# A change to a kernel

A Trainium2 kernel in raw Bass. Each change is traced through the code before it is run; then its result is given, and at the end why.

## The inputs

From the reference program:

~~~python
D_MODEL = 1024
BATCH = 1
SEQ = 512
DEPTH = 1
RET_HEADS = 8
RET_DK = 64
RET_DV = 128
RET_CHUNK = 128
DIFF_HEADS = 8
DIFF_DK = 64
DIFF_DV = 2 * DIFF_DK
Q_BLOCK = 128
EPS = 1e-6
RET_QK = RET_HEADS * RET_DK
RET_V = RET_HEADS * RET_DV
DIFF_QK = DIFF_HEADS * 2 * DIFF_DK
DIFF_V = DIFF_HEADS * DIFF_DV
IN_SPLITS = (RET_QK, RET_QK, RET_V, RET_V, DIFF_QK, DIFF_QK, DIFF_V, DIFF_V, D_MODEL, D_MODEL)
N_IN = 2 * RET_QK + 2 * RET_V + 2 * DIFF_QK + 2 * DIFF_V + 2 * D_MODEL
D_MIX = D_MODEL
A_HEAD_DIM = 64
A_HEADS = (D_MIX // 2) // A_HEAD_DIM
A_WIDTH = A_HEADS * A_HEAD_DIM
DILATED_PATTERNS = ((128, 1), (512, 4), (2048, 16))
BLOCK = 128
B_HEADS = 8
QK_NOPE_DIM = 64
QK_ROPE_DIM = 32
V_HEAD_DIM = (D_MIX - A_WIDTH) // B_HEADS
B_WIDTH = B_HEADS * V_HEAD_DIM
Q_LORA_RANK = 256
KV_LORA_RANK = 128
ROPE_THETA = 10000.0
REL_BUCKETS = 32
REL_MAX_DISTANCE = 2048
IN_COLS = sum(IN_SPLITS_2)
_drawn_inputs = setup_inputs
def setup_inputs(seed=0):
    out = dict(first_inputs(seed))
    for name, value in second_inputs(seed + 1).items():
        if name != "x":
            out[name + "_2"] = value
    return out
def setup_inputs(seed=0):
    import zlib
    import numpy as np
    out = dict(_drawn_inputs(seed))
    spreads = {}
    factors = {'norm_g': 3.206,
     'ret_norm_g': 8.0,
     'diff_q_norm_g': 8.0,
     'diff_k_norm_g': 8.0,
     'diff_lq1': 200.0,
     'diff_lk1': 53.648,
     'diff_lq2': 8.0,
     'diff_lk2': 8.0,
     'diff_sub_norm_g': 8.0,
     'rel_bias_2': 8.0,
     'norm_gain_2': 6.105,
     'a_q_gain_2': 8.0,
     'a_k_gain_2': 8.0,
     'q_c_gain_2': 8.0,
     'kv_c_gain_2': 8.0,
     'qn_gain_2': 8.0,
     'qr_gain_2': 8.0,
     'kn_gain_2': 8.0,
     'kr_gain_2': 8.0}
    for name, (base, spread) in spreads.items():
        noise = np.random.default_rng([zlib.crc32(name.encode()), seed]).standard_normal(out[name].shape)
        drawn = base * np.exp(spread * noise) if base else spread * noise
        out[name] = __import__('jax').numpy.asarray(drawn.astype(out[name].dtype))
    for name, factor in factors.items():
        out[name] = (out[name] * factor).astype(out[name].dtype)
    return out
~~~

## The kernel

This version passes the check below. Parts that the changes do not touch are left out, as marked.

~~~python
from contextlib import ExitStack
import numpy as np
import concourse.bass as bass
from concourse import mybir
F32 = mybir.dt.float32
F32R = mybir.dt.float32r
I32 = mybir.dt.int32
ALU = mybir.AluOpType
ACT = mybir.ActivationFunctionType
AX = mybir.AxisListType
P = 128
S = 512
D = 1024
TT = S // P
KD = D // P
# ... lines 16 to 21 left out
QL, KVL, ROPE, NOPE = 256, 128, 32, 64
# ... lines 23 to 25 left out
RAW_SLOTS, CHUNK = 2, 2
SPLIT_SLOTS = 4
NCOL = 44
# ... lines 29 to 33 left out
def plan():
    g = []
    g += [("w_in", 512 * i, 512, KD, "copy", 512 * i) for i in range(4)]
    g += [("w_in", 7168 + 512 * i, 512, KD, "tanh", 512 * i) for i in range(2)]
    g += [("w_in", 2048 + 512 * i, 512, KD, "gate", 512 * i) for i in range(2)]
    g += [("ret_w_o", 512 * i, 512, KD, "mix", 512 * i) for i in range(2)]
    for i in range(2):
        g += [("w_in", 3072 + 1024 * j + 512 * i, 512, KD, "copy", 1024 * j + 512 * i) for j in range(3)]
        g += [("w_in", 6144 + 512 * i, 512, KD, "gate_d", 512 * i)]
    g += [("w_in", 8192 + 512 * i, 512, KD, "tanh", 512 * i) for i in range(2)]
# ... lines 44 to 53 left out
GROUPS = plan()
NG = len(GROUPS)
NK = [g[3] for g in GROUPS]
SLAB0 = [sum(NK[:i]) for i in range(NG)]
GROUP_OF = [g for g in range(NG) for _ in range(NK[g])]
CHUNKS = [(g, k, min(CHUNK, NK[g] - k)) for g in range(NG) for k in range(0, NK[g], CHUNK)]
CHUNK_OF = [c for c, (_, _, n) in enumerate(CHUNKS) for _ in range(n)]
CHUNK_START = [SLAB0[g] + k for g, k, _ in CHUNKS]
BY_ACT = [g[4] in ("copy", "copykv", "tanh") for g in GROUPS]
G_RET_OUT, G_DIFF_OUT, G_OUT, G_LAYER2, G_UQ, G_UKV, G_OUT2 = 8, 20, 22, 24, 27, 29, 34
# ... lines 64 to 72 stand in the diff
def diff_due(v):
    if v < DIFF_FIRST:
        return 0
# ... lines 76 to 92 left out
def in_steps(g):
    return in_diff(g) or in_heads(g)
# ... lines 95 to 107 left out
NORMED_INPUT = [g[0] in ("w_in", "w_in_2") for g in GROUPS]
def shape_constants():
    f = np.float32
    lg = np.log1p(-np.exp2(f(-5.0) - np.arange(RH, dtype=f))).astype(f)
    pos = np.arange(P, dtype=f)
    rel = pos[None, :] - pos[:, None]
    decay_t = np.where(rel[None] >= 0, np.exp(np.maximum(rel, 0)[None] * lg[:, None, None]), 0).astype(f)
    k_decay = np.exp((P - 1.0 - pos)[:, None] * lg[None]).astype(f)
    q_decay = np.exp((pos + 1.0)[:, None] * lg[None]).astype(f)
    chunk = np.exp(P * lg).astype(f)
# ... lines 118 to 124 left out
    bucket = np.where(dd < 16, dd, np.minimum(large, 31))
    count = sum(((dd % r == 0) & (dd // r <= w // r)).astype(int) for w, r in ((128, 1), (512, 4), (2048, 16)))
    valid = (d >= 0) & (count > 0)
    onehot = ((bucket[None] == np.arange(32)[:, None]) & valid[None]).astype(f)
    logc = np.where(valid, np.log(np.maximum(count, 1)), MASKED).astype(f)
    inv_freq = (10000.0 ** (-np.arange(0, ROPE, 2, dtype=np.float64) / ROPE)).astype(f)
    small = np.concatenate([k_decay, q_decay, chunk_cols, np.tile(inv_freq[None], (P, 1))], 1).astype(f)
    return {
        "c_ident": np.eye(P, dtype=f),
        "c_decay": np.ascontiguousarray(decay_t.transpose(1, 0, 2)).reshape(P, RH * P),
        "c_small": np.ascontiguousarray(small),
        "c_alibi": alibi, "c_causal": causal, "c_onehot": onehot,
        "c_logc": np.tile(logc[None], (H, 1)).astype(f),
    }
def build(nc, a):
    with ExitStack() as ctx:
        def sb(name, shape, dt, scope=ctx):
            return scope.enter_context(nc.sbuf_tensor(name, shape, dt))
        def sem(name):
            return ctx.enter_context(nc.semaphore(name))
# ... lines 145 to 149 left out
        x_sb = sb("x_sb", [P, TT, D], F32)
        hT_hi = sb("hT_hi", [P, KD, S], F32R)
        hT_lo = sb("hT_lo", [P, KD, S], F32R)
        raw = sb("raw", [P, RAW_SLOTS, CHUNK, 512], F32)
# ... lines 154 to 163 left out
            z_ret = sb("z_ret", [P, TT, 2048], F32, scope)
        sb("z_place", [P, TT, 3072], F32)
        with ExitStack() as scope:
# ... lines 167 to 172 stand in the diff
        with ExitStack() as scope:
            cT_hi = sb("cT_hi", [P, 3, S], F32R, scope)
            cT_lo = sb("cT_lo", [P, 3, S], F32R, scope)
# ... lines 176 to 182 left out
        tmp = sb("tmp", [P, 2, 512], F32)
        ident = sb("ident", [P, P], F32)
        cols_in = sb("cols_in", [P, NCOL], F32)
        cols = sb("cols", [P, NCOL], F32)
# ... lines 187 to 206 left out
        probs = sgd_sb[:, :, :].rearrange("p t d -> p (t d)").rearrange("p (n j s) -> p n j s", n=4, j=2)
        onehot = prob[0:32, 0, :, :].rearrange("p a b -> p (a b)")[:, 0:640]
        logc = prob[0:H, 1, :, :].rearrange("p a b -> p (a b)")[:, 0:640]
        bias_row = tmp[0:H, :, :].rearrange("p a b -> p (a b)")[:, 0:640]
        bias_dram = nc.dram_tensor("bias_dram", [H, 640], F32)
        Z = [ctx.enter_context(nc.psum_tensor(f"Z{i}", [P, 512], F32)) for i in range(4)]
        A = [ctx.enter_context(nc.psum_tensor(f"A{i}", [P, 512], F32)) for i in range(4)]
        kdec_c, qdec_c, chunk_c, freq_c = small[:, 0:8], small[:, 8:16], small[:, 16:20], small[:, 20:36]
        rms_ready, rms_mm, rms_in_row = sem("rms_ready"), sem("rms_mm"), sem("rms_in_row")
# ... lines 216 to 223 stand in the diff
        raw_ready = [sem("raw_ready0"), sem("raw_ready1")]
        hi_ready, lo_ready, slab_used, z_ready = sem("hi_ready"), sem("lo_ready"), sem("slab_used"), sem("z_ready")
        z_by_act, z_by_dve, th_ready, th_used = sem("z_by_act"), sem("z_by_dve"), sem("th_ready"), sem("th_used")
        t_ready, t_hi, t_lo = sem("t_ready"), sem("t_hi"), sem("t_lo")
        sq_ready, sq_used, src_ready = sem("sq_ready"), sem("sq_used"), sem("src_ready")
        acc_ready = sem("acc_ready")
        cols_ready, lam_dots, lam_exps, lam_ready = sem("cols_ready"), sem("lam_dots"), sem("lam_exps"), sem("lam_ready")
        row_mm, row_ready, o_normed = sem("row_mm"), sem("row_ready"), sem("o_normed")
        gated, head_normed = sem("gated"), sem("head_normed")
        r_t, r_turned, r_s, r_u, r_i, r_x = (sem(n) for n in ("r_t", "r_turned", "r_s", "r_u", "r_i", "r_x"))
        r_kf, r_pf, r_sf = sem("r_kf"), sem("r_pf"), sem("r_sf")
        r_xe, r_o, q_zeros, q_latent = sem("r_xe"), sem("r_o"), sem("q_zeros"), sem("q_latent")
        qk_t, qk_out, bias_r = sem("qk_t"), sem("qk_out"), sem("bias_r")
        s_mm, s_max, s_exp, s_comb = sem("s_mm"), sem("s_max"), sem("s_exp"), sem("s_comb")
        s_inv, s_scaled = sem("s_inv"), sem("s_scaled")
        gd_tanh, o_squared = sem("gd_tanh"), sem("o_squared")
        p_t, p_out, o_mm, o_out = sem("p_t"), sem("p_out"), sem("o_mm"), sem("o_out")
        trig_in, trig, latent = sem("trig_in"), sem("trig"), sem("latent")
        dve_chain, pool_chain = sem("dve_chain"), sem("pool_chain")
# ... lines 243 to 249 left out
        def slab_freed(eng, s):
            g = GROUP_OF[s]
            if s == SLAB0[g] + NK[g] - 1:
# ... lines 253 to 256 left out
        def tanh_of(g):
            return sgd_sb if g > G_DIFF else sg_sb
        def diff_qk_bank(w, i):
            return A[2] if w else A[2 + i]
        def diff_probs(j, n, w):
            return x_sb[:, n % 4, 512 * j:512 * j + w]
# ... lines 263 to 271 left out
        turn_dst = {"h": (hT_hi, hT_lo), "o": (oT_hi, oT_lo)}
        turn_src = {"x": x_sb, "o": o_sb, "m": m_sb}
        def turn_gain(g, k):
            c = TURNED[g][2]
            return cols[:, 41:42] if c == 41 else cols[:, c + k:c + k + 1]
# ... lines 277 to 298 left out
        def pair_split(p):
            return (cT_hi[:, p, :], cT_lo[:, p, :]) if p < 3 else (hT_hi[:, p, :], hT_lo[:, p, :])
        block = ctx.enter_context(nc.Block())
        @block.sync
        def _(sp):
            def chunk(c):
                g, k, n = CHUNKS[c]
                name, col, width = GROUPS[g][0:3]
                if c >= RAW_SLOTS:
# ... lines 308 to 332 stand in the diff
                    sp.dma_start(bias_dram[:, :], bias_row).then_inc(row_out, 16)
                    sp.wait_ge(row_out, 16)
                if g == G_DIFF_OUT + 1 and k == 0:
                    sp.wait_ge(p_t, 4 * H)
                    sp.wait_ge(s_comb, 4 * H)
                    for t in range(TT):
                        sp.dma_start(x_sb[:, t, :], a["x"][0, P * t:P * (t + 1), :]).then_inc(x_again, 16)
                if g == G_LAYER2 and k == 0:
                    sp.wait_ge(bias_r, H)
                    sp.dma_start(dist[:, :], a["c_causal"]).then_inc(causal_in, 16)
                for p, at in enumerate(((G_LAYER2 + 1, 0), (G_LAYER2 + 1, 0), (G_GATES, 4), (G_GATES + 1, 0))):
                    if (g, k) == at:
                        if p < 2:
                            sp.wait_ge(s_max, 8 * H)
                            sp.wait_ge(rms_ready, 2)
                        else:
                            sp.wait_ge(h_max, 8 * (p - 1))
                        for j in range(2):
# ... lines 351 to 353 left out
                            sp.dma_start(head_bias(slot), shifted).then_inc(dil_in[slot], 16)
                chunk(c)
            for i in range(2):
                for t in range(TT):
                    sp.wait_ge(z_by_dve, dve_evacs[NG - 2 + i] + t + 1)
                    sp.dma_start(a["out"][0, P * t:P * (t + 1), 512 * i:512 * i + 512],
                                 x_sb[:, t, 512 * i:512 * i + 512]).then_inc(out_done, 16)
            sp.wait_ge(out_done, 16 * 2 * TT)
        @block.scalar
        def _(act):
            count = {"t": 0, "th": 0, "acc": 0}
# ... lines 365 to 371 stand in the diff
                         raw[:, c % RAW_SLOTS, s - CHUNK_START[c], 0:width]).then_inc(hi_ready, 1)
            def take(g, t):
                _, _, width, _, kind, arg = GROUPS[g]
                if kind != "gateT":
                    act.wait_ge(z_ready, 4 * g + t + 1)
                if kind == "copy":
                    if g == G_RET_OUT + 2 and t == 0:
                        act.wait_ge(z_by_dve, dve_evacs[G_RET_OUT + 2])
                    if NORMED_INPUT[g]:
                        layer = int(g >= G_LAYER2)
                        act.wait_ge(rms_ready, layer + 1)
                        act.activation((z_ret if g < G_RET else z_sb)[:, t, arg:arg + width], Z[t][:, 0:width], ACT.Copy,
                                       scale=rms[:, layer, 0, t:t + 1]).then_inc(z_by_act, 1)
                    else:
                        act.copy(z_sb[:, t, arg:arg + width], Z[t][:, 0:width]).then_inc(z_by_act, 1)
                elif kind == "copykv":
                    act.copy(m_sb[:, t, arg:arg + width], Z[t][:, 0:width]).then_inc(z_by_act, 1)
                elif kind == "tanh":
                    act.activation(tanh_of(g)[:, t, arg:arg + width], Z[t][:, :], ACT.Tanh,
                                   scale=rms[:, 0, 1, t:t + 1]).then_inc(z_by_act, 1)
                elif kind == "gate_d":
                    if t >= 2:
                        act.wait_ge(z_by_dve, dve_evacs[g] + t - 1)
                    elif g == G_DIFF:
# ... lines 396 to 398 left out
                    act.activation(tmp[:, t % 2, :], Z[t][:, :], ACT.Tanh,
                                   scale=rms[:, 0, 1, t:t + 1]).then_inc(gd_tanh, 1)
                elif kind in ("gate", "gateT"):
                    if count["th"] >= 2:
                        act.wait_ge(th_used, count["th"] - 1)
                    if kind == "gateT":
                        act.wait_ge(z_by_dve, dve_evacs[g] + t + 1)
                        act.activation(tmp[:, t % 2, :], gateT[:, arg // P + t, :], ACT.Tanh,
                                       scale=0.5).then_inc(th_ready, 1)
                    else:
                        act.activation(tmp[:, t % 2, :], Z[t][:, :], ACT.Tanh,
                                       scale=rms[:, 0, 1, t:t + 1]).then_inc(th_ready, 1)
                    count["th"] += 1
            def turned(dst, gain):
# ... lines 413 to 423 stand in the diff
            def retention(stage):
                def turned_q(p):
                    act.wait_ge(r_t, turn_job("q", p) + 1)
                    for hh in range(2):
                        rows = slice(RDK * hh, RDK * (hh + 1))
                        last = act.copy(ret_queries(p)[rows, hh, :], A[2][rows, :])
                    last.then_inc(r_turned, 1)
                def turned_k(p):
                    act.wait_ge(r_t, turn_job("k", p) + 1)
                    act.activation(kT[:, p % 2, :], A[2][:, :], ACT.Copy, scale=RDK ** -0.5).then_inc(r_turned, 1)
# ... lines 434 to 452 left out
            def diff_queries(w):
                act.wait_ge(qk_t, 2 * w + 1)
                act.activation(qT[:, w % 2, :], diff_qk_bank(w, 0)[:, :], ACT.Copy,
                               scale=cols[:, 35:36]).then_inc(qk_out, 1)
            def diff_keys(w):
                act.wait_ge(qk_t, 2 * w + 2)
                act.activation(kT[:, w % 2, :], diff_qk_bank(w, 1)[:, :], ACT.Copy,
                               scale=cols[:, 36:37]).then_inc(qk_out, 1)
# ... lines 461 to 482 left out
            def heads_turned(p, c):
# ... lines 484 to 487 left out
                act.activation((kT if c % 2 else qT)[0:K, slot, :], bank[0:K, :], ACT.Copy, scale=gain).then_inc(h_qk, 1)
            def heads():
                N = 4 * H
                def pair_raw(p):
                    act.wait_ge(h_o, 4 * p + 4)
                    act.copy(o_raw(p), A[3][:, :]).then_inc(pair_out, 1)
# ... lines 494 to 499 left out
                def exps(n, j):
                    w = P * (n % 4 + 1)
                    act.wait_ge(h_max, 2 * n + j + 1)
                    act.activation(probs[:, n % 4, j, 0:w], probs[:, n % 4, j, 0:w], ACT.Exp, bias=nmax[:, j, n:n + 1],
                                   scale=-1.0, accum_out=rsum[:, n, j:j + 1]).then_inc(h_exp, 1)
# ... lines 505 to 522 left out
            def heads_slot(g, k, steps):
                v = TT * (KD * (g - G_VALUES) + k)
                hi(SLAB0[g] + k + 3)
# ... lines 526 to 528 left out
                for t in range(TT):
                    for _ in range(heads_due(v + t) - heads_due(v + t - 1)):
# ... lines 531 to 533 left out
            def diff_slot(g, k, steps):
                s, v = SLAB0[g] + k, TT * (KD * (g - G_DIFF0) + k)
                hi(s + 3)
# ... lines 537 to 539 left out
                if g + 1 in EARLY and k >= 4:
                    turned(turn_dst[TURNED[g + 1][1]][0][:, k - 4, :], turn_gain(g + 1, k - 4))
                for t in range(TT):
                    for _ in range(diff_due(v + t) - diff_due(v + t - 1)):
# ... lines 544 to 557 stand in the diff
                        take(g - 1, t)
                    if n > 2:
                        hi(SLAB0[g] + 2)
# ... lines 561 to 573 left out
                if g:
                    if g - 1 == G_LAT:
                        act.wait_ge(z_by_act, act_evacs[g])
                        for t in range(TT):
                            for i, (c0, c1) in enumerate(((0, 256), (256, 384), (384, 416))):
                                act.activation(tmp[:, 0, 0:c1 - c0], z_sb[:, t, Z_CQ + c0:Z_CQ + c1], ACT.Square,
# ... lines 580 to 584 left out
                    if g - 1 == G_CT:
                        for k in range(3):
                            turned(cT_hi[:, k, :], cols[:, 32 + k:33 + k])
                        act.wait_ge(rms_mm, 1)
# ... lines 589 to 605 stand in the diff
                        retention(k // 2 - 1)
                    if g + 1 in EARLY and k >= 4:
                        turned(turn_dst[TURNED[g + 1][1]][0][:, k - 4, :], turn_gain(g + 1, k - 4))
                    if g in TURNED and k < 7:
                        turned(dst[:, k + 1, :], turn_gain(g, k + 1))
        @block.gpsimd
        def _(pool):
# ... lines 613 to 618 left out
            def lo(s):
# ... lines 620 to 622 left out
                pool.tensor_tensor(w_lo[:, s % SPLIT_SLOTS, 0:width],
                                   raw[:, c % RAW_SLOTS, s - CHUNK_START[c], 0:width],
                                   w_hi[:, s % SPLIT_SLOTS, 0:width], ALU.subtract).then_inc(lo_ready, 1)
            def square(src, width, buf=bias):
# ... lines 627 to 630 left out
                if len(src.shape) == 3:
                    dst = dst.rearrange("p (t e) -> p t e", t=src.shape[1])
                pool.tensor_tensor(dst, src, src, ALU.mult).then_inc(sq_ready, 1)
                count["sq"] += 1
            def retention(stage):
                def decayed_keys(p):
                    if p >= 2:
                        pool.wait_ge(r_u, p - 1)
                    for hh in range(2):
                        h = 2 * p + hh
                        last = pool.tensor_scalar(kd_f[:, p % 2, :, RDK * hh:RDK * (hh + 1)],
                                                  z_ret[:, 0:3, 512 + RDK * h:512 + RDK * (h + 1)],
# ... lines 643 to 648 stand in the diff
                    decayed_keys(1)
                for p in range(1, RH // 2 + 1) if stage == KD else ():
                    if p + 1 < RH // 2:
# ... lines 652 to 656 left out
            def latent_square(q):
# ... lines 658 to 662 left out
                else:
                    t, half = divmod(i, 2)
                    square(z_sb[:, t, Z_QLAT + 384 * half:Z_QLAT + 384 * (half + 1)], 384, squares_2)
            def latent_queries(step):
# ... lines 667 to 669 left out
                half = ROPE // 2
                t1, t2 = rope[:, :, :, 0:half], rope[:, :, :, half:ROPE]
                spare = m_sb[:, :, :].rearrange("p t (h e) -> p t h e", h=H)
                a1, a2 = spare[:, :, :, 0:half], spare[:, :, :, half:ROPE]
                sin = sin_k.unsqueeze(2).broadcast_to([P, TT, H, half])
                cos = cos_k.unsqueeze(2).broadcast_to([P, TT, H, half])
                t = step % TT
                if step < 3 * TT:
                    if step < TT:
                        q, f = q4[:, t, :, 0:NOPE], rstd[:, 8 * t:8 * t + 8].unsqueeze(2).broadcast_to([P, H, NOPE])
                    elif step < 2 * TT:
# ... lines 681 to 685 left out
                out, x, y, op = ((a1, t1, sin, ALU.mult), (a2, t2, sin, ALU.mult), (t1, t1, cos, ALU.mult),
                                 (t2, t2, cos, ALU.mult), (t1, t1, a2, ALU.subtract), (t2, t2, a1, ALU.add))[step - 3 * TT]
# ... lines 688 to 714 left out
            def heads():
                N = 4 * H
                def scale(n, j):
# ... lines 718 to 729 left out
                def low(n):
                    if n in SPLIT_STEP:
# ... lines 732 to 734 left out
                        pool.tensor_tensor(lo_, o_raw(p), hi_, ALU.subtract).then_inc(pair_lo, 1)
# ... lines 736 to 775 left out
            for g in range(NG + 1):
# ... lines 777 to 795 left out
                for k in range(3, n):
                    lo(SLAB0[g] + k)
                    if g == G_RET and k < KD - 1:
                        retention(k)
                    if g and g - 1 in HEAD_NORM and k < 7:
                        c0, t = HEAD_NORM[g - 1], k - 3
                        pool.wait_ge(z_by_act, act_evacs[g - 1] + t + 1)
                        square(z_sb[:, t, c0:c0 + 512], 512, squares_2 if g >= G_LAYER2 else bias)
        @block.vector
        def _(dve):
# ... lines 806 to 828 left out
                    dve.engine_nop().then_inc(latent, 1)
            def turned(dst_lo, dst_hi, gain):
                dve.wait_ge(t_hi, count["t"] + 1)
# ... lines 832 to 837 stand in the diff
                                       ALU.mult, ALU.add))
                rsqrt(TT)
                link(dve.tensor_copy(rms[:, layer, 0, :], rstd[:, 0:TT]))
                dve.tensor_scalar(rms[:, layer, 1, :], rstd[:, 0:TT], 0.5, None, ALU.mult).then_inc(rms_ready, 1)
# ... lines 842 to 860 left out
            def head_norm(c0, squares):
                for t in range(TT):
                    head_sums(t, squares)
                for _ in head_scale(c0):
                    pass
            def take(g, t):
                _, _, width, _, kind, arg = GROUPS[g]
# ... lines 868 to 870 left out
                if kind == "gate_d":
                    dve.wait_ge(gd_tanh, arg // 512 * TT + t + 1)
                    if g == G_DIFF and t == 0:
                        dve.wait_ge(t_lo, TURN0[G_RET_OUT] + KD)
                    dve.scalar_tensor_tensor(o_sb[:, t, arg:arg + 512], tmp[:, t % 2, :], 1.0, zt, ALU.add,
# ... lines 876 to 892 left out
                elif kind == "mixadd":
# ... lines 894 to 897 left out
                    dve.tensor_tensor(m, m, tmp[:, t % 2, :], ALU.add).then_inc(gated, 1)
# ... lines 899 to 947 left out
            def retention():
                def states(p):
# ... lines 950 to 952 left out
                    for c in range(3):
                        src = (A[3], A[3], A[2])[c]
# ... lines 955 to 999 left out
            def diff():
                N = 4 * H
                for n in range(N + 4):
# ... lines 1003 to 1016 left out
                    if 0 <= n - LAG < N:
# ... lines 1018 to 1022 left out
                        dve.tensor_copy(pT[:, 0, m % 2, 0:wm], A[2][:, 0:wm]).then_inc(p_out, 1)
# ... lines 1024 to 1060 left out
            def heads():
# ... lines 1062 to 1076 left out
                def turned_probs(m, j):
# ... lines 1078 to 1081 left out
                    dve.tensor_copy(pT[:, m % 2, j, 0:w], A[2][:, 0:w]).then_inc(h_pt_out, 1)
# ... lines 1083 to 1116 left out
            def rotate(view, heads, cos, sin, scr):
                half = ROPE // 2
# ... lines 1119 to 1130 left out
            def latent_start():
# ... lines 1132 to 1162 left out
                rotate(k_rope.unsqueeze(2), 1, cos_k, sin_k, tmp)
# ... lines 1164 to 1175 left out
            def latent_norms():
# ... lines 1177 to 1185 left out
                    link(dve.tensor_copy(k4[:, t, :, NOPE:MLA_K],
                                         k_rope[:, t, :].unsqueeze(1).broadcast_to([P, H, ROPE])))
                    yield
# ... lines 1189 to 1195 stand in the diff
            link(dve.tensor_scalar(cols[:, 37:38], cols_in[:, 37:38], DK ** -0.5, None, ALU.mult))
            link(dve.tensor_scalar(cols[:, 39:40], cols_in[:, 39:40], MLA_K ** -0.5, None, ALU.mult))
            dve.engine_nop().then_inc(cols_ready, 1)
# ... lines 1199 to 1203 left out
            for g in range(NG):
                if in_diff(g):
                    for k in range(KD):
                        diff_slot(g, k, steps, norms)
                    continue
                if in_heads(g):
# ... lines 1210 to 1221 stand in the diff
                        turned(d_lo[:, k, :], d_hi[:, k, :], turn_gain(g + 1, k))
# ... lines 1223 to 1228 stand in the diff
                                                      ALU.mult, ALU.add, lam[:, i:i + 1]))
                    dve.engine_nop().then_inc(lam_dots, 1)
                    for part in (ret_queries(0), ret_queries(1)):
# ... lines 1232 to 1238 left out
                    link(dve.tensor_tensor(bias_row[:, 0:512], A[0][0:H, :], logc[:, 0:512], ALU.add))
                    dve.tensor_tensor(bias_row[:, 512:640], A[1][0:H, 0:128], logc[:, 512:640],
                                      ALU.add).then_inc(row_ready, 1)
                if g == G_RET:
                    dve.wait_ge(lam_exps, 1)
                    link(dve.tensor_tensor(lam[:, 1:2], lam[:, 3:4], lam[:, 2:3], ALU.subtract))
# ... lines 1245 to 1249 left out
                if g == G_CT:
                    for k in range(3):
                        turned(cT_lo[:, k, :], cT_hi[:, k, :], cols[:, 32 + k:33 + k])
                if g in HEAD_NORM:
                    head_norm(HEAD_NORM[g], squares_2 if g >= G_LAYER2 else bias)
        @block.tensor
        def _(pe):
# ... lines 1257 to 1261 left out
            def turn(src, k):
                q = count["t"]
                if q >= 4:
                    pe.wait_ge(t_lo, q - 3)
                for t in range(TT):
                    last = pe.transpose(A[q % 4][:, P * t:P * (t + 1)], src[:, t, P * k:P * (k + 1)], ident[:, :])
# ... lines 1268 to 1414 left out
            def heads_turn(p, c):
# ... lines 1416 to 1419 left out
                src = head_source(p, c)
# ... lines 1421 to 1426 left out
            def heads():
# ... lines 1428 to 1441 left out
                def turn_probs(m, j):
# ... lines 1443 to 1445 left out
                    for kb in range(m % 4 + 1):
                        kk = slice(P * kb, P * (kb + 1))
                        last = pe.transpose(A[2][:, kk], probs[:, m % 4, j, kk], ident[:, :])
                    last.then_inc(h_pt, 1)
                    last_turn.append((h_pt_out, 2 * m + j + 1))
                def outputs(m):
# ... lines 1452 to 1457 left out
                    for kb in range(i + 1):
                        kk = slice(P * kb, P * (kb + 1))
                        for j in range(2):
                            last = pe.matmul(A[3][64 * j:64 * (j + 1), P * i:P * (i + 1)], head_values(p, j, kb),
# ... lines 1462 to 1481 left out
                    yield
                yield
# ... lines 1484 to 1492 stand in the diff
                    elif g == G_OUT:
                        pe.wait_ge(gated, 4 * (half + 1))
                    else:
                        pe.wait_ge(z_by_dve, dve_evacs[G_OUT] + 4 * (half + 1))
                if g == G_DIFF_OUT and k == 3:
                    pe.wait_ge(o_out, H)
                turn(turn_src[TURNED[g][0]], k)
            def project(g):
                _, _, width, nk, kind, _ = GROUPS[g]
                if G_RET_OUT <= g < G_RET_OUT + 2 or G_DIFF_OUT <= g < G_DIFF_OUT + 2:
                    a_hi, a_lo, k0 = oT_hi, oT_lo, 0
                elif G_UQ <= g < G_UKV + 2:
                    a_hi, a_lo, k0 = cT_hi, cT_lo, 0 if g < G_UKV else 2
                else:
                    a_hi, a_lo, k0 = hT_hi, hT_lo, 0
                for k in range(4 if g in TURNED and g not in EARLY else 0):
# ... lines 1509 to 1514 stand in the diff
                        pe.wait_ge(pair_lo, k + 1)
                    if g >= G_OUT2:
                        a_hi, a_lo = (cT_hi, cT_lo) if k < 3 else (hT_hi, hT_lo)
# ... lines 1518 to 1529 left out
                    if g + 1 in EARLY and k >= 4:
# ... lines 1531 to 1533 left out
                    for t in range(TT):
# ... lines 1535 to 1545 left out
                        elif t == TT - 1:
                            last.then_inc(slab_used, 1)
                        if in_diff(g):
                            v = TT * (KD * (g - G_DIFF0) + k) + t
                            for _ in range(diff_due(v) - diff_due(v - 1)):
                                next(steps)
                        if in_heads(g):
                            v = TT * (KD * (g - G_VALUES) + k) + t
                            for _ in range(heads_due(v) - heads_due(v - 1)):
# ... lines 1555 to 1567 stand in the diff
                if g == G_RET:
                    retention(KD)
                    pe.wait_ge(r_o, RH)
                if g == G_CT:
# ... lines 1572 to 1583 stand in the diff
    nc = bacc.Bacc("TRN2", target_bir_lowering=False, num_devices=1, dynamic_dma_scratch_size=1024)
    get = lambda n: np.ascontiguousarray(inputs[n])
    tiles = lambda n: get(n).reshape(-1, P).T
    twice = lambda n: np.concatenate([get(n).reshape(-1, 1)] * 2, 0)
    ones = lambda n: np.ones((n, 1), np.float32)
    cols = np.concatenate([
        tiles("norm_g"), tiles("ret_norm_g"), tiles("diff_sub_norm_g"), tiles("norm_gain_2"), tiles("q_c_gain_2"),
        tiles("kv_c_gain_2"), twice("diff_q_norm_g"), twice("diff_k_norm_g"), twice("a_q_gain_2"), twice("a_k_gain_2"),
        np.concatenate([get("qn_gain_2").reshape(-1, 1), ones(64)]),
# ... lines 1593 to 1599 stand in the diff
        "rel_bias_2": get("rel_bias_2"),
        **{n: get(n)[0] for n in ("w_in", "ret_w_o", "diff_w_o", "w_out", "w_in_2", "w_uq_2", "w_ukv_2", "w_out_2")},
        **shape_constants(),
# ... lines 1603 to 1609 left out
~~~

## The check

Each version is built for the chip and then run in the instruction-level simulator with its race detector on. The run must end, and the outputs must be finite and agree with the reference within bounds. A version can fail by a data race, a semaphore race, a deadlock, NaN or inf, wrong values, a read of memory that it has not written, or a refusal by the build. The simulator fills memory that was never written with NaN and refuses most reads of bytes that still belong to an earlier tile.

## Change 1, to the kernel above

~~~diff
--- before.py
+++ after.py
@@ -64,9 +64,12 @@
 G_ROW, G_LAM, G_RET0, G_RET, G_LAT, G_CT, G_VALUES, G_GATES = 1, 2, 3, 4, 24, 26, 31, 32
 G_QD, G_DIFF, G_DIFF0, G_DIFF1 = 10, 13, 13, 19
 HEAD_NORM = {10: 0, 11: 1024, 14: 512, 15: 1536, 25: 0, 26: 512}
-TURNED = {0: ("x", "h", 0), G_RET_OUT: ("o", "o", 8), G_DIFF_OUT: ("o", "o", 16), G_OUT: ("m", "h", 41),
+TURNED = {G_RET_OUT: ("o", "o", 8), G_DIFF_OUT: ("o", "o", 16), G_OUT: ("m", "h", 41),
           G_LAYER2: ("x", "h", 24)}
 TURN0 = {g: KD * i for i, g in enumerate(TURNED)}
+TURN_LAT = KD * len(TURNED)
+XT_DMAS = [1, 2, 3, 3, 4, 4, 5, 5]
+WARM = 8
 EARLY = (G_RET_OUT, G_DIFF_OUT, G_OUT)
 SQUARES = RH + TT * (len(HEAD_NORM) + 3)
 DIFF_FIRST, DIFF_SECOND, DIFF_THIRD, DIFF_LAST = 10, 116, 160, 208
@@ -167,6 +170,7 @@
             decay = sb("decay", [P, RH, P], F32, scope)
         m_sb = sb("m_sb", [P, TT, D], F32)
         sgd_sb = sb("sgd_sb", [P, TT, D], F32)
+        xT = sgd_sb[:, :, :].rearrange("p t d -> p (t d)").rearrange("p (k s) -> p k s", k=KD)
         gateT = o_sb[:, :, :].rearrange("p t d -> p (t d)").rearrange("p (k s) -> p k s", k=KD)
         qT = sb("qT", [P, 4, S], F32)
         kT = sb("kT", [P, 4, S], F32)
@@ -216,8 +220,8 @@
         pair_out, pair_gated, pair_hi, pair_lo = sem("pair_out"), sem("pair_gated"), sem("pair_hi"), sem("pair_lo")
         h_turned, h_qk, h_mm, h_max, h_exp = sem("h_turned"), sem("h_qk"), sem("h_mm"), sem("h_max"), sem("h_exp")
         h_inv, h_scaled, h_pt, h_pt_out, h_o = sem("h_inv"), sem("h_scaled"), sem("h_pt"), sem("h_pt_out"), sem("h_o")
-        x_loaded = [sem("x_loaded0"), sem("x_loaded1")]
-        c_loaded, d_loaded = sem("c_loaded"), sem("d_loaded")
+        x_loaded, xt_loaded, x_hi, x_lo = sem("x_loaded"), sem("xt_loaded"), sem("x_hi"), sem("x_lo")
+        g_loaded, c_loaded, d_loaded, warm = sem("g_loaded"), sem("c_loaded"), sem("d_loaded"), sem("warm")
         x_again, causal_in, row_out = sem("x_again"), sem("causal_in"), sem("row_out")
         dil_in = [sem(f"dil_in{i}") for i in range(4)]
         out_done = sem("out_done")
@@ -308,25 +312,36 @@
                     sp.wait_ge(lo_ready, CHUNK_START[c - RAW_SLOTS] + CHUNKS[c - RAW_SLOTS][2])
                 src = a[name][P * k:P * (k + n), col:col + width].rearrange("(s p) c -> p s c", p=P)
                 sp.dma_start(raw[:, c % RAW_SLOTS, 0:n, 0:width], src).then_inc(raw_ready[c % RAW_SLOTS], 16)
+            def x_turned(k, n):
+                src = a["xT"][P * k:P * (k + n), :].rearrange("(s p) c -> p s c", p=P)
+                sp.dma_start(xT[:, k:k + n, :], src).then_inc(xt_loaded, 16)
+            def first_slab(k):
+                sp.dma_start(raw[:, 0, k, :], a["w_in"][P * k:P * (k + 1), 0:512]).then_inc(raw_ready[0], 16)
+            sp.dma_start(cols_in[:, :], a["cols"]).then_inc(g_loaded, 16)
+            x_turned(0, 1)
+            first_slab(0)
+            x_turned(1, 1)
+            first_slab(1)
+            x_turned(2, 2)
+            chunk(1)
+            x_turned(4, 2)
+            x_turned(6, 2)
             sp.dma_start(ident[:, :], a["c_ident"]).then_inc(c_loaded, 16)
-            sp.dma_start(cols_in[:, :], a["cols"]).then_inc(c_loaded, 16)
             sp.dma_start(small[:, :], a["c_small"]).then_inc(c_loaded, 16)
-            for half in range(2):
-                for t in range(TT):
-                    sp.dma_start(x_sb[:, t, 512 * half:512 * half + 512],
-                                 a["x"][0, P * t:P * (t + 1), 512 * half:512 * half + 512]).then_inc(x_loaded[half], 16)
-                if half == 0:
-                    chunk(0)
-            chunk(1)
+            chunk(2)
+            for t in range(TT):
+                sp.dma_start(x_sb[:, t, :], a["x"][0, P * t:P * (t + 1), :]).then_inc(x_loaded, 16)
+            chunk(3)
             sp.dma_start(onehot, a["c_onehot"]).then_inc(d_loaded, 16)
             sp.dma_start(logc, a["c_logc"]).then_inc(d_loaded, 16)
             sp.dma_start(rel_b[:, :], a["rel_bias_2"]).then_inc(d_loaded, 16)
             sp.dma_start(decay[:, :, :], a["c_decay"].rearrange("p (h n) -> p h n", h=RH)).then_inc(d_loaded, 16)
+            chunk(4)
             sp.dma_start(dist[:, :], a["c_alibi"]).then_inc(d_loaded, 16)
             sp.dma_start(rope_g[:, :, :], a["rope_gains"].to_broadcast([P, 2, ROPE])).then_inc(d_loaded, 16)
             sp.dma_start(lam_v[:, :, :], a["lam_vectors"].to_broadcast([P, 4, DK])).then_inc(d_loaded, 16)
             sp.dma_start(pos_i[:, :], a["positions"]).then_inc(d_loaded, 16)
-            for c in range(2, len(CHUNKS)):
+            for c in range(5, len(CHUNKS)):
                 g, k, n = CHUNKS[c]
                 if g == G_LAM and k == 6:
                     sp.wait_ge(row_ready, 1)
@@ -365,7 +380,10 @@
             def hi(s):
                 g, c = GROUP_OF[s], CHUNK_OF[s]
                 width = GROUPS[g][2]
-                act.wait_ge(raw_ready[c % RAW_SLOTS], 16 * (c // RAW_SLOTS + 1))
+                if c == 0:
+                    act.wait_ge(raw_ready[0], 16 * (s + 1))
+                else:
+                    act.wait_ge(raw_ready[c % RAW_SLOTS], 16 * (c // RAW_SLOTS + 1 + (c % RAW_SLOTS == 0)))
                 if s >= SPLIT_SLOTS:
                     slab_freed(act, s - SPLIT_SLOTS)
                 act.copy(w_hi[:, s % SPLIT_SLOTS, 0:width],
@@ -413,11 +431,14 @@
                 act.wait_ge(t_ready, count["t"] + 1)
                 act.activation(dst, A[count["t"] % 4][:, :], ACT.Copy, scale=gain).then_inc(t_hi, 1)
                 count["t"] += 1
+            def x_high(k):
+                act.wait_ge(xt_loaded, 16 * XT_DMAS[k])
+                act.activation(hT_hi[:, k, :], xT[:, k, :], ACT.Copy, scale=cols_in[:, k:k + 1]).then_inc(x_hi, 1)
             def row_squares(layer):
                 for t in range(TT):
                     if layer:
                         act.wait_ge(z_by_dve, dve_evacs[G_LAYER2])
-                        act.wait_ge(t_lo, 32)
+                        act.wait_ge(t_lo, TURN0[G_LAYER2])
                     c = 4 * layer + t
                     act.activation(o_sb[:, t, :], x_sb[:, t, :], ACT.Square,
                                    accum_out=acc[:, c:c + 1]).then_inc(acc_ready, 1)
@@ -544,14 +565,16 @@
                         next(steps)
                     if k == KD - 1:
                         take(g, t)
+            act.wait_ge(g_loaded, 16)
+            for k in range(3):
+                x_high(k)
+                hi(k)
             act.wait_ge(cols_ready, 1)
             act.activation(cols[:, 35:36], cols_in[:, 35:36], ACT.Copy, scale=DK ** -0.5)
             steps, head_steps = diff(), heads()
             for g in range(NG + 1):
                 n = NK[g] if g < NG else 0
-                for k in range(0 if g and in_steps(g - 1) else min(n, 2)):
-                    if g == 0:
-                        turned(hT_hi[:, k, :], turn_gain(g, k))
+                for k in range(0 if g == 0 or in_steps(g - 1) else min(n, 2)):
                     hi(SLAB0[g] + k)
                 if g and not in_steps(g - 1):
                     for t in range(TT):
@@ -589,17 +612,17 @@
                         act.copy(rms_row[:, :], A[3][:, :]).then_inc(rms_in_row, 1)
                 if g in TURNED:
                     dst = turn_dst[TURNED[g][1]][0]
-                    for k in range(2 if g == 0 else 4, 4) if g in (0, *EARLY) else range(4):
+                    for k in range(0 if g in EARLY else 4):
                         turned(dst[:, k, :], turn_gain(g, k))
+                    if g == G_LAYER2:
+                        row_squares(1)
+                for k in range(3, n):
                     if g == 0:
-                        hi(SLAB0[g] + 2)
-                    if g in (0, G_LAYER2):
-                        if g == 0:
-                            act.wait_ge(x_loaded[0], 16 * TT)
-                            act.wait_ge(x_loaded[1], 16 * TT)
-                        row_squares(int(g > 0))
-                for k in range(3, n):
+                        x_high(k)
                     hi(SLAB0[g] + k)
+                    if g == 0 and k == 5:
+                        act.wait_ge(x_loaded, 16 * TT)
+                        row_squares(0)
                     if g == G_RET and k < KD - 1:
                         retention(k)
                     if g == G_RET0 and k in (5, 7):
@@ -643,6 +666,7 @@
                                                   kdec_c[:, h:h + 1], 0.125, ALU.mult, ALU.mult)
                     last.then_inc(r_kf, 1)
                 if stage == 0:
+                    pool.wait_ge(c_loaded, 32)
                     pool.wait_ge(z_by_act, 16)
                     decayed_keys(0)
                 if stage == 3:
@@ -832,6 +856,10 @@
                 dve.scalar_tensor_tensor(dst_lo, A[count["t"] % 4][:, :], gain, dst_hi,
                                          ALU.mult, ALU.subtract).then_inc(t_lo, 1)
                 count["t"] += 1
+            def x_low(k):
+                dve.wait_ge(x_hi, k + 1)
+                dve.scalar_tensor_tensor(hT_lo[:, k, :], xT[:, k, :], cols_in[:, k:k + 1], hT_hi[:, k, :],
+                                         ALU.mult, ALU.subtract).then_inc(x_lo, 1)
             def row_rms(layer):
                 dve.wait_ge(acc_ready, TT * (layer + 1))
                 link(dve.tensor_scalar(rs_a[:, 0:TT], acc[:, TT * layer:TT * (layer + 1)], 1.0 / D, EPS,
@@ -1189,7 +1217,8 @@
                 for part in range(4):
                     query_norms(part)
                     yield
-            dve.wait_ge(c_loaded, 48)
+            dve.memset(tmp[:, 0, 0:256], 0.0).then_inc(warm, 1)
+            dve.wait_ge(g_loaded, 16)
             link(dve.tensor_copy(cols[:, :], cols_in[:, :]))
             link(dve.tensor_scalar(cols[:, 8:16], cols_in[:, 8:16], 0.5, None, ALU.mult))
             link(dve.tensor_scalar(cols[:, 16:24], cols_in[:, 16:24], 1.0 - LAM_INIT, 0.5, ALU.mult, ALU.mult))
@@ -1210,12 +1239,16 @@
                     for k in range(KD):
                         heads_slot(g, k, head_steps, norms2, gates)
                     continue
+                if g == 0:
+                    for k in range(KD):
+                        x_low(k)
+                    row_rms(0)
                 if g in TURNED:
                     d_hi, d_lo = turn_dst[TURNED[g][1]]
                     for k in range(4 if g in EARLY else 0, KD):
                         turned(d_lo[:, k, :], d_hi[:, k, :], turn_gain(g, k))
-                        if k == 3 and g in (0, G_LAYER2):
-                            row_rms(int(g > 0))
+                        if k == 3 and g == G_LAYER2:
+                            row_rms(1)
                 if g + 1 in EARLY:
                     d_hi, d_lo = turn_dst[TURNED[g + 1][1]]
                     for k in range(4):
@@ -1223,6 +1256,7 @@
                 for t in range(TT):
                     take(g, t)
                 if g == G_ROW:
+                    dve.wait_ge(c_loaded, 32)
                     dve.wait_ge(d_loaded, 16 * 8)
                     for i in range(2):
                         link(dve.tensor_tensor_reduce(rs_b[:, 0:DK], lam_v[:, 2 * i, :], lam_v[:, 2 * i + 1, :], 1.0, 0.0,
@@ -1484,9 +1518,7 @@
             def turn_when_ready(g, k):
                 half = k // 4
                 if k % 4 == 0:
-                    if g == 0:
-                        pe.wait_ge(x_loaded[half], 16 * TT)
-                    elif g == G_RET_OUT:
+                    if g == G_RET_OUT:
                         pe.wait_ge(th_used, 4 * (half + 1))
                     elif g == G_DIFF_OUT:
                         pe.wait_ge(o_normed, 4 * (half + 2))
@@ -1509,6 +1541,8 @@
                     turn_when_ready(g, k)
                 for k in range(nk):
                     s = SLAB0[g] + k
+                    if g == 0:
+                        pe.wait_ge(x_lo, k + 1)
                     if g in TURNED:
                         pe.wait_ge(t_lo, TURN0[g] + k + 1)
                     if g == G_OUT2:
@@ -1555,13 +1589,15 @@
                                 next(head_steps)
                     if g in TURNED and k < 4:
                         turn_when_ready(g, k + 4)
-            pe.wait_ge(c_loaded, 48)
+            pe.wait_ge(warm, 1)
+            for _ in range(WARM):
+                pe.matmul(A[3][:, 0:256], tmp[:, 0, 0:P], tmp[:, 0, 0:256], start=True, stop=True)
             steps, head_steps = diff(), heads()
             for g in range(NG):
                 project(g)
                 if g == G_ROW:
+                    pe.wait_ge(c_loaded, 32)
                     pe.wait_ge(d_loaded, 16 * 8)
-                    pe.wait_ge(t_lo, KD)
                     pe.matmul(A[0][0:H, 0:512], rel_b[:, :], onehot[:, 0:512], start=True, stop=True)
                     pe.matmul(A[1][0:H, 0:128], rel_b[:, :], onehot[:, 512:640], start=True,
                               stop=True).then_inc(row_mm, 1)
@@ -1572,12 +1608,12 @@
                     pe.wait_ge(src_ready, 8)
                     for k in range(3):
                         turn(z_sb[:, :, Z_CQ:Z_CQ + 384], k)
-                    pe.wait_ge(t_lo, 40)
+                    pe.wait_ge(t_lo, TURN_LAT)
                     for t in range(TT):
                         last = pe.matmul(A[3][:, P * t:P * (t + 1)], rms[:, 1, 0, t:t + 1].broadcast_to([P, P]),
                                          ident[:, :], start=True, stop=True)
                     last.then_inc(rms_mm, 1)
-                    pe.wait_ge(t_lo, 43)
+                    pe.wait_ge(t_lo, TURN_LAT + 3)
 def kernel(**inputs):
     import concourse.bacc as bacc
     from concourse.bass_utils import run_bass_kernel_spmd as run
@@ -1593,7 +1629,7 @@
         np.concatenate([get("kn_gain_2").reshape(-1, 1), ones(64)]),
         np.full((P, 3), 0.5, np.float32)], 1)
     arrays = {
-        "x": get("x"), "cols": np.ascontiguousarray(cols),
+        "x": get("x"), "xT": np.ascontiguousarray(get("x")[0].T), "cols": np.ascontiguousarray(cols),
         "rope_gains": np.ascontiguousarray(np.stack([get("qr_gain_2"), get("kr_gain_2")], 1)),
         "lam_vectors": np.ascontiguousarray(np.stack([get(f"diff_{n}") for n in ("lq1", "lk1", "lq2", "lk2")], 1)),
         "positions": np.ascontiguousarray(get("positions_2").reshape(TT, P).T),
~~~

### Trace

1. Hunks in order.
 - Constants: group 0 leaves `TURNED`, so `TURN0` becomes {8: 0, 20: 8, 22: 16, 24: 24}; `TURN_LAT` = 32, `XT_DMAS` and `WARM` are new.
 - Memory: `xT` is a view of `sgd_sb` as [P, 8, 512].
 - Semaphores: `x_loaded` becomes one; `xt_loaded`, `x_hi`, `x_lo`, `g_loaded` and `warm` are new.
 - SP: new start order, chunk 0 split into two DMAs, x loaded whole per row tile, chunks 2 to 4 hoisted.
 - ACT: `hi` waits differently; `x_high` is new; the `t_lo` constant is renamed; the start and group 0 are rewritten.
 - Pool: waits `c_loaded` 32 before `decayed_keys`.
 - DVE: `x_low`, a memset of `tmp`, `row_rms(0)` moved, a `c_loaded` wait at `G_ROW`.
 - PE: group 0 turns are gone, it waits `x_lo`, and has eight warm matmuls into `A[3]`.
 - Host: the `xT` array.

2. Turn counts. Before, groups 0, 8, 20, 22 and 24 had `TURN0` 0, 8, 16, 24 and 32; now everything is 8 lower. The literal `t_lo` 32 becomes `TURN0[G_LAYER2]` = 24; 40 and 43 become 32 and 35. Banks `A[q % 4]` keep their phase, since 8 is a multiple of 4. The first four turns lose their `t_lo` wait, but no earlier turn has filled a bank. The counts agree.

3. SBUF bytes of `xT`. `decay` is 8*128*4 = 4096 bytes in a scope closed before `m_sb` of 16384 bytes is placed, so it should fall under `m_sb` and stay short of `sgd_sb`. The printed later writers of `sgd_sb` are the tanh outputs with g > 13; they wait for `z_ready`, hence for PE, which waited for every `x_lo`. No early overlap appears.

4. Does SP's new order deadlock? Before any blocking SP wait come cols, xT slabs, the two halves of chunk 0 and chunk 1. `chunk(2)` waits `lo_ready` 2, needing `hi(0)` and `hi(1)`, whose inputs are all issued. x comes next, without a wait. `chunk(3)` waits `lo_ready` 4; ACT does `hi(3)` at k = 3, before its `x_loaded` wait at k = 5. `hi(4)` needs slab 0 freed, thus `x_lo` 1 from DVE, which waits only `g_loaded` and `x_hi`. `chunk(4)` waits `lo_ready` 6, after x is issued. ACT finishes `row_squares(0)` and goes on. No cycle is seen. Pool's opening lines for group 0 are left out.

5. Constants loaded late. `c_loaded` now has two DMAs and each wait is for 32, the full total. PE first needs `ident` from `G_ROW` = 1 on or in retention from group 3, after its wait. Pool waits before `kdec_c`; DVE waits at `G_ROW`. `cols_in` is one DMA on `g_loaded`, waited for at 16 by ACT and DVE. `d_loaded` still counts onehot, logc, rel_b, decay, dist, rope_g, lam_v and pos_i: eight, awaited as 128. These are whole counts.

6. Warm matmuls. `dve.memset(tmp[:, 0, 0:256], 0.0)` raises `warm` before PE reads. All eight write `A[3]` within 256 columns of one bank. Later writers of `tmp` follow PE signals issued after these matmuls, and PE's matmuls complete in order. Nothing printed reads `A[3]` before PE writes it again. The removed `t_lo` KD wait before `A[0]` and `A[1]` guarded group 0 turns that no longer exist.

7. `x_high` and `x_low` operands. ACT reads fp32 `xT` and a [P, 1] scale from `cols_in`, writes F32R `hT_hi`; DVE computes `xT * gain - hT_hi` after `x_hi` k + 1. ACT and DVE each increment in order on a FIFO queue, so `x_hi` and `x_lo` counts identify their slab. The form is the same as `turned`, with SBUF in place of PSUM.

8. Does `xt_loaded` identify its DMA? `x_turned` runs five times: (0,1), (1,1), (2,2), (4,2), (6,2), each `.then_inc(xt_loaded, 16)`. SP puts no wait between them, so all five can be in flight at once. ACT waits `16 * XT_DMAS[k]`: 16 for k = 0, 32 for k = 1, 48 for k = 2 and 3, 64 for 4 and 5, 80 for 6 and 7. Only 80 is the total. The wait for 16 is meant for slab 0, yet it can be met by increments of slab 0's DMA together with those of slab 1's.

9. Could the shared SP queue order them? The Trainium skill's DMA page says that completion is not FIFO per issuing engine, and that two in-flight DMAs sharing a semaphore let a wait for 16·(k+1) pass before DMA k has landed; it asks for one semaphore per in-flight slot. Nothing else stands before `act.activation(hT_hi[:, k, :], xT[:, k, :], ...)` in the first trip. So the wait for 16 is ambiguous, and the read of `xT[:, 0, :]` rests on it.

10. The same question for chunk 0. `first_slab(0)` and `first_slab(1)` both add 16 to `raw_ready[0]` with no wait between, and `hi(0)` waits `16 * (s + 1)` = 16. That is a second wait of the same kind. `hi(1)` waits 32, the whole; chunk 2 raises the count to 48 only after `lo_ready` 2, so `16 * (1 + 1 + 1)` = 48 is sound. Chunk 1 is alone on `raw_ready[1]`.

11. Contrast with the previous text. It held `x_loaded[0]` and `x_loaded[1]` apart, each awaited at 16 * TT, and `raw_ready` had one DMA in flight per semaphore. The new single `x_loaded` is awaited at 64, its total for four DMAs, so it is sound. Only `xt_loaded` and the split chunk 0 break the pattern.

12. Weighing. Buffers, counts and progress hold in the printed lines. The partial waits on `xt_loaded` (16, 32, 48, 64 out of 80) and on `raw_ready[0]` (16 out of 32) can be met by different DMAs' increments. They come at ACT's very first instructions, on every schedule, before any value could go wrong. The data race behind them is the same fault one step later. The forecast is a semaphore race, first at `x_high(0)`; the remaining doubt is whether the detector treats DMAs of one queue as ordered.

Verdict before the run: it fails with a semaphore race (chance of passing: 27 in 100).

### Result

The version failed with a semaphore race.

~~~text
SemaphoreRace: Activation (I-381) waits for semaphore $118 xt_loaded >= 16, which can be met by SP (I-53) (incremented it to 16) and also by SP (I-59) (incremented it to 64): on hardware the wait may pass after either.
~~~

## Trying a fix

Step 8 found it: Activation's `xt_loaded >= 16` in `x_high(0)` can be met by SP I-53 or SP I-59. Each of the five `x_turned` DMAs needs its own semaphore; likewise `first_slab(0)` must leave `raw_ready[0]`, the same slip that step 10 names.

~~~diff
--- before.py
+++ after.py
@@ -69,5 +69,5 @@
 TURN0 = {g: KD * i for i, g in enumerate(TURNED)}
 TURN_LAT = KD * len(TURNED)
-XT_DMAS = [1, 2, 3, 3, 4, 4, 5, 5]
+XT_DMAS = [0, 1, 2, 2, 3, 3, 4, 4]
 WARM = 8
 EARLY = (G_RET_OUT, G_DIFF_OUT, G_OUT)
@@ -221,5 +221,6 @@
         h_turned, h_qk, h_mm, h_max, h_exp = sem("h_turned"), sem("h_qk"), sem("h_mm"), sem("h_max"), sem("h_exp")
         h_inv, h_scaled, h_pt, h_pt_out, h_o = sem("h_inv"), sem("h_scaled"), sem("h_pt"), sem("h_pt_out"), sem("h_o")
-        x_loaded, xt_loaded, x_hi, x_lo = sem("x_loaded"), sem("xt_loaded"), sem("x_hi"), sem("x_lo")
+        x_loaded, slab0_ready, x_hi, x_lo = sem("x_loaded"), sem("slab0_ready"), sem("x_hi"), sem("x_lo")
+        xt_loaded = [sem(f"xt_loaded{i}") for i in range(5)]
         g_loaded, c_loaded, d_loaded, warm = sem("g_loaded"), sem("c_loaded"), sem("d_loaded"), sem("warm")
         x_again, causal_in, row_out = sem("x_again"), sem("causal_in"), sem("row_out")
@@ -315,7 +316,8 @@
             def x_turned(k, n):
                 src = a["xT"][P * k:P * (k + n), :].rearrange("(s p) c -> p s c", p=P)
-                sp.dma_start(xT[:, k:k + n, :], src).then_inc(xt_loaded, 16)
+                sp.dma_start(xT[:, k:k + n, :], src).then_inc(xt_loaded[XT_DMAS[k]], 16)
             def first_slab(k):
-                sp.dma_start(raw[:, 0, k, :], a["w_in"][P * k:P * (k + 1), 0:512]).then_inc(raw_ready[0], 16)
+                ready = raw_ready[0] if k else slab0_ready
+                sp.dma_start(raw[:, 0, k, :], a["w_in"][P * k:P * (k + 1), 0:512]).then_inc(ready, 16)
             sp.dma_start(cols_in[:, :], a["cols"]).then_inc(g_loaded, 16)
             x_turned(0, 1)
@@ -381,8 +383,8 @@
                 g, c = GROUP_OF[s], CHUNK_OF[s]
                 width = GROUPS[g][2]
-                if c == 0:
-                    act.wait_ge(raw_ready[0], 16 * (s + 1))
+                if s == 0:
+                    act.wait_ge(slab0_ready, 16)
                 else:
-                    act.wait_ge(raw_ready[c % RAW_SLOTS], 16 * (c // RAW_SLOTS + 1 + (c % RAW_SLOTS == 0)))
+                    act.wait_ge(raw_ready[c % RAW_SLOTS], 16 * (c // RAW_SLOTS + 1))
                 if s >= SPLIT_SLOTS:
                     slab_freed(act, s - SPLIT_SLOTS)
@@ -433,5 +435,5 @@
                 count["t"] += 1
             def x_high(k):
-                act.wait_ge(xt_loaded, 16 * XT_DMAS[k])
+                act.wait_ge(xt_loaded[XT_DMAS[k]], 16)
                 act.activation(hT_hi[:, k, :], xT[:, k, :], ACT.Copy, scale=cols_in[:, k:k + 1]).then_inc(x_hi, 1)
             def row_squares(layer):
~~~

Each `xt_loaded` entry and `slab0_ready` now receives one DMA and is awaited at its full 16. `raw_ready[0]` reaches 16 with slab 1 and 32 with chunk 2, issued only after `lo_ready` 2. Five more semaphores are needed, which likely fit. The main risk is a fault hidden behind the early failure, perhaps in a left-out view of `sgd_sb` or a left-out wait; the printed counts agree. Chance of passing: 80 in 100.

The patched version passed the check.

The pass bears out that the partial waits on `xt_loaded` and on `raw_ready[0]` were the fault: each `xt_loaded` entry and `slab0_ready` has one DMA, awaited at 16. The patch cures the fault and adds no wait; it costs five semaphores. "needs its own semaphore" and "must leave `raw_ready[0]`" are too strong: awaiting the totals, 80 and 32, would also do, but lose early starts. The forecast's left-out view or wait was a guess, and no fault showed there. The patched version was not run on a chip.

## Why change 1 failed

The rule is on the Trainium skill's DMA page: DMAs in flight together that share a semaphore can each supply part of a count, so it asks for one semaphore per in-flight slot; a wait that asks for their total would also do. An increment that the wait does not count is safe when it is ordered after the wait or after the increments that the wait counted. Before the change, group 0 awaited `x_loaded[half]` at its whole `16 * TT`, and one DMA brought chunk 0. A chip would be at risk too: that page reports stale partitions on trn2. This version was not run on one.

The trace in hindsight. The verdict before the run was right; steps 8 and 9 decided it. Step 3 is false in "The printed later writers of `sgd_sb` are the tanh outputs": `exps` also writes `probs`, a view of `sgd_sb`, though later. Step 10's "Chunk 1 is alone on `raw_ready[1]`" holds only for the DMAs in flight at that point: every odd chunk raises it, and chunk 3 is held back by `lo_ready` 4, so its conclusion stands. Step 12 is false in "They come at ACT's very first instructions": that holds for the waits for 16, 32 and the first 48, but the second 48 and the waits for 64 come in group 0's loop, after the wait for `cols_ready`. Step 9's "Nothing else stands before" passes over ACT's wait for `g_loaded`, which covers only `cols_in`.

Step 10's second fault was reported by no run; the patched version removes it together with the first.

The result settles step 12's doubt: the checker does not take the increments of one queue's DMAs on one semaphore as ordered by the queue alone. Steps 3, 4 and 6 rested partly on left-out lines; the pass of the patched version, which keeps those parts, supports them in the simulator.

To carry over. When a change splits a load into several DMAs so that compute can start on the first piece, check whether any wait asks for less than the total of all increments in flight on that semaphore. If it does, give the pieces separate semaphores, await the total, or issue the later pieces only after the wait has passed or the counted pieces have landed. One queue that issues them all does not supply that order.
